# A change to a kernel

A Trainium2 kernel in raw Bass. Each change is traced through the code before it is run; then its result is given, and at the end why.

## The inputs

From the reference program:

~~~python
D_MODEL = 1024
BATCH = 1
SEQ = 512
DEPTH = 2
N_MIXERS = 2
N_A = (DEPTH + N_MIXERS - 1) // N_MIXERS
N_B = DEPTH // N_MIXERS
RWKV_HEAD = 64
RWKV_HEADS = D_MODEL // RWKV_HEAD
D_DECAY_LORA = max(32, int(round(1.8 * D_MODEL ** 0.5 / 32)) * 32)
D_AAA_LORA = max(32, int(round(1.8 * D_MODEL ** 0.5 / 32)) * 32)
D_MV_LORA = max(32, int(round(1.3 * D_MODEL ** 0.5 / 32)) * 32)
D_GATE_LORA = max(32, int(round(0.6 * D_MODEL ** 0.8 / 32)) * 32)
GN_EPS = RWKV_HEAD * 1e-5
ATT_HEADS = 16
ATT_HEAD_DIM = D_MODEL // ATT_HEADS
KV_LATENT = 128
IDX_HEADS = 8
IDX_DIM = 64
TOPK_MAX = 256
TOPK_DIV = 4
Q_BLOCK = 128
DSA_PROJ = ATT_HEADS * ATT_HEAD_DIM + KV_LATENT + IDX_HEADS * IDX_DIM + IDX_DIM + IDX_HEADS
REL_BUCKETS = 32
REL_MAX_DIST = 128
FFN_HIDDEN = -(-8 * D_MODEL // (3 * 256)) * 256
DEEPNORM_ALPHA = (2 * DEPTH) ** 0.25
DEEPNORM_BETA = (8 * DEPTH) ** -0.25
LN_EPS = 1e-5
DEPTH_2 = 1
D_CONV = D_MODEL // 2
CONV_WIDTH = 31
M_INNER = D_MODEL // 2
def setup_inputs(seed=0):
    out = dict(first_inputs(seed))
    for name, value in second_inputs(seed + 1).items():
        if name != "x":
            out[name + "_2"] = value
    return out
def setup_inputs(seed=0):
    import zlib
    import numpy as np
    out = dict(_drawn_inputs(seed))
    spreads = {}
    factors = {'rwkv_w1': 8.0,
     'rwkv_w2': 8.0,
     'rwkv_a1': 4.34,
     'rwkv_a2': 4.394,
     'rwkv_k_k': 8.0,
     'rwkv_k_a': 5.073,
     'rwkv_lnx_g': 8.0,
     'rwkv_lnx_b': 7.549,
     'dsa_kv_norm': 8.0,
     'b_ada_2': 3.035,
     'g_norm1_2': 8.0,
     'conv_dw_b_2': 8.0,
     'conv_ln_g_2': 8.0,
     'conv_ln_b_2': 8.0,
     'qk_conv_b_2': 8.0,
     'm_norm_g_2': 8.0,
     'g_norm2_2': 4.995,
     'b_rg_2': 8.0,
     'b_re_2': 7.502,
     'g_final_2': 2.756}
    for name, (base, spread) in spreads.items():
        noise = np.random.default_rng([zlib.crc32(name.encode()), seed]).standard_normal(out[name].shape)
        drawn = base * np.exp(spread * noise) if base else spread * noise
        out[name] = __import__('jax').numpy.asarray(drawn.astype(out[name].dtype))
    for name, factor in factors.items():
        out[name] = (out[name] * factor).astype(out[name].dtype)
    return out
~~~

## The kernel

This version passes the check below. Parts that the changes do not touch are left out, as marked.

~~~python
import math
from contextlib import ExitStack
import concourse.bass as bass
import numpy as np
from concourse import mybir
from concourse.alu_op_type import AluOpType as ALU
F32 = mybir.dt.float32
I32 = mybir.dt.int32
U32 = mybir.dt.uint32
F32R = mybir.dt.float32r
ACT = mybir.ActivationFunctionType
AX = mybir.AxisListType
P = 128
D = 1024
T = 512
KD = D // P
NT = T // P
HALF = 512
# ... lines 19 to 25 left out
    def link(ins):
        count[0] += 1
        ins.then_inc(sem, 1)
        engine.wait_ge(sem, count[0])
    return link
def low_half(engine, low, x, high):
    return engine.tensor_tensor(low, x, high.bitcast(F32), ALU.subtract)
# ... lines 33 to 36 left out
class Room:
    def __init__(self, nc, ctx, phase):
        self.nc, self.ctx, self.phase = nc, ctx, phase
        self.sems = []
        ctx.callback(self.clear)
    def sb(self, name, shape, dt=F32):
        return self.ctx.enter_context(self.nc.sbuf_tensor(f"{self.phase}_{name}", shape, dt))
# ... lines 44 to 51 left out
    def sem(self, name):
        sem = self.nc.alloc_semaphore(f"{self.phase}_{name}")
# ... lines 54 to 60 left out
def by_lane(vector):
    return vector.rearrange("(p k) -> p k", k=KD)
def spread(row, n=P):
    return row.rearrange("(a d) -> a d", a=1).broadcast_to([n, row.shape[0]])
def first_slice(z):
    return z[:, :].rearrange("p (a k n) -> p a k n", a=2, k=KD)
def load_first_slice(engine, stay, w_in, z_loaded):
# ... lines 68 to 74 stand in the diff
    STEADY = NF - WO_RING
    PIECE = 6 * D // PIECES
    gate = mod[5 * D:6 * D]
    x, ident, sc, sh = (stay[n] for n in ("x", "ident", "sc", "sh"))
    with ExitStack() as ctx:
        room = Room(nc, ctx, phase)
# ... lines 81 to 84 left out
        with ExitStack() as down_ctx:
            down = Room(nc, down_ctx, phase)
# ... lines 87 to 98 left out
        room.sems.append(z_loaded)
# ... lines 100 to 109 left out
        nsum_high = room.sb("nsum_high", [P, 2, PIECE], F32R)
        nbias = room.sb("nbias", [1, 2, PIECE])
        nrow = room.sb("nrow", [1, 2, PIECE])
# ... lines 113 to 119 stand in the diff
        nw_loaded = [room.sem(f"nw_loaded{i}") for i in range(2)]
        nstored = [room.sem(f"nstored{i}") for i in range(2)]
        next_w_v = next_w.rearrange("(p k) n -> p k n", k=KD)
# ... lines 123 to 125 left out
        w_in_v = w_in.rearrange("(p k) n -> p k n", k=KD)
        w_out_v = w_out.rearrange("(f p) n -> f p n", p=P)
        with nc.Block() as block:
            @block.sync
            def _(sp):
                def load_piece(p, b):
                    cols = bass.ds(p * PIECE, PIECE)
                    sp.dma_start(nw[:, b, :, :], next_w_v[:, :, cols]).then_inc(nw_loaded[b], 16)
                    sp.dma_start(nbias[:, b, :], row(next_b)[:, cols]).then_inc(nw_loaded[b], 16)
# ... lines 135 to 140 left out
                def pair(i):
                    for h in range(2):
                        if isinstance(i, int):
                            for b in range(2):
                                sp.wait_ge(s["nsum_done"], 2 * h + b + 2)
                                load_piece(2 * h + b + 2, b)
                        else:
                            sp.wait_ge(s["nsum_done"], i * 2 + (h + 4))
# ... lines 149 to 192 left out
                    nc.tensor.matmul(bank[4 + b][:, 0:PIECE], ones[:, :], nsum_low[:, b, :], start=False, stop=True).then_inc(s["n_psum"], 1)
# ... lines 194 to 239 left out
            def _(act):
# ... lines 241 to 246 left out
                def cast_in(n, h):
                    if isinstance(n, int) and n == 0:
                        act.wait_ge(z_loaded, 32)
                    else:
                        act.wait_ge(wi_loaded[h], (n // 2 if isinstance(n, int) else (n - h)) * (32 if isinstance(n, int) else 16) + 32 * h)
                    nc.scalar.copy(wi_high[h][:, :, :, :], wi[h][:, :, :, :]).then_inc(s["wi_highs"], 1)
                cast_in(0, 0)
                for k in range(KD):
                    act.wait_ge(s["xT_psum"], k + 1)
                    nc.scalar.activation(xT[:, k, :], bank[k][:, :], ACT.Identity, bias=sh[:, k:k + 1],
                                         scale=sc[:, k:k + 1]).then_inc(s["xT_done"], 1)
                act.wait_ge(s["cond_loaded"], 16)
                nc.scalar.activation(sig[:, :], cond[:, :], ACT.Sigmoid).then_inc(s["sig_done"], 1)
# ... lines 260 to 275 left out
                    pair(i, True)
                pair(PAIRS - 1, False)
# ... lines 278 to 283 stand in the diff
            def _(dve):
                link = chain(dve, s["steps"])
                nc.vector.memset(marks[:, 0:1], 0.0).then_inc(s["act_done"], 2)
                nc.vector.memset(marks[:, 2:3], 0.0).then_inc(s["nsum_done"], 1)
                nc.vector.memset(marks[:, 3:4], 0.0).then_inc(s["nrow_done"], 2)
                for i in range(2):
                    nc.vector.memset(marks[:, 4 + i:5 + i], 0.0).then_inc(nstored[i], 16)
                nc.vector.tensor_scalar(ones[:, :], ident[:, :], 0.0, 1.0, ALU.mult, ALU.add).then_inc(s["cond_done"], 1)
                def split_in(n, h):
                    dve.wait_ge(s["wi_highs"], n + 1)
                    low_half(nc.vector, wi_low[h][:, :, :, :], wi[h][:, :, :, :], wi_high[h][:, :, :, :]).then_inc(s["wi_split"], 1)
                def split_out(f):
                    slot = f % WO_RING
                    dve.wait_ge(wo_loaded[slot], f // WO_RING * 16 + 16)
# ... lines 298 to 301 left out
                    low_half(nc.vector, wo_low[slot][:, :], wo[slot][:, :], wo_high[slot][:, :]).then_inc(s["wo_split"], 1)
# ... lines 303 to 315 left out
                    nc.vector.tensor_scalar(total, nw[:, b, 0, :], cond[:, 0:1], None, ALU.mult).then_inc(s["nsteps"], 1)
# ... lines 317 to 321 left out
                    nc.vector.tensor_tensor(total[0:1, :], total[0:1, :], nbias[:, b, :], ALU.add).then_inc(s["nsum_biased"], 1)
                    dve.wait_ge(s["nsum_biased"], p + 1)
                    nc.vector.tensor_copy(nsum_high[:, b, :], total).then_inc(s["nsum_high"], 1)
# ... lines 325 to 363 left out
def deepnorm_rows(nc, dve, link, bank_of, y_psum, x, gt, y, g, b, v_loaded, st, mv, rstd, var_done, root, normed, out=None):
# ... lines 365 to 381 left out
        link(nc.vector.scalar_tensor_tensor(out=y[:, t, :], in0=y[:, t, :], scalar=mv[:, t, 0:1], in1=g[:, :], op0=ALU.subtract, op1=ALU.mult))
        nc.vector.scalar_tensor_tensor(out=out[:, t, :], in0=y[:, t, :], scalar=rstd[:, t:t + 1], in1=b[:, :], op0=ALU.mult, op1=ALU.add).then_inc(normed, 1)
HEADS = 16
# ... lines 385 to 389 left out
def rwkv_project(nc, room, buf, stay, x_in, cond_in, ada_w, ada_b, w, ident_dram):
# ... lines 391 to 393 left out
    xs_own, ident = stay["xs"], stay["ident"]
# ... lines 395 to 404 left out
    bias = room.sb("bias", [P, 2, KD])
    affine = room.sb("affine", [P, 2, KD])
    sh, sc = affine[:, 0, :], affine[:, 1, :]
# ... lines 408 to 431 left out
    bank = [room.ps(f"bank{i}", [P, HALF]) for i in range(8)]
    ident_loaded = room.sem("ident_loaded")
    x_loaded = room.sem("x_loaded")
    v_loaded = room.sem("v_loaded")
    cond_loaded = room.sem("cond_loaded")
    ada_loaded = [room.sem(f"ada_loaded{k}") for k in range(KD)]
    bias_loaded = room.sem("bias_loaded")
    sig_done = room.sem("sig_done")
    cond_done = room.sem("cond_done")
# ... lines 441 to 443 left out
    rows_loaded = room.sem("rows_loaded")
    ring_loaded = [room.sem(f"ring_loaded{i}") for i in range(2)]
    consts = room.sem("consts")
    vec_psum = room.sem("vec_psum")
    vec_done = room.sem("vec_done")
    xT_psum = room.sem("xT_psum")
    h_done = room.sem("h_done")
# ... lines 451 to 456 left out
    steps = room.sem("steps")
# ... lines 458 to 471 left out
    with nc.Block() as block:
# ... lines 473 to 591 left out
        def _(act):
# ... lines 593 to 595 left out
            for k in range(KD):
                act.wait_ge(xT_psum, k + 1)
                nc.scalar.activation(hT[:, k, 1:T + 1], bank[k][:, :], ACT.Identity, bias=sh[:, k:k + 1],
                                     scale=sc[:, k:k + 1]).then_inc(h_done, 1)
# ... lines 600 to 734 left out
def chunk_masks():
    i = np.arange(CHUNK)
    late, early = i[:, None], i[None, :]
# ... lines 738 to 743 left out
def rwkv_chunks(nc, room, buf, Y, acc, stay, ada_w, ada_b, masks_dram):
# ... lines 745 to 752 left out
    ident = stay["ident"]
# ... lines 754 to 762 left out
    S = room.sb("S", [P, 2, KD, HD])
# ... lines 764 to 1024 left out
def rwkv_finish(nc, room, buf, Y, acc, stay, next_w_in, z_loaded, x_in, mod, w, ln_g, ln_b):
    V, G, BON = buf["V"], buf["G"], buf["BON"]
    w_out = buf["AR"][:, :, :, :].rearrange("p q a t -> p q (a t)")
    x, ident, sc, sh = (stay[n] for n in ("x", "ident", "sc", "sh"))
# ... lines 1029 to 1043 left out
    bank = [room.ps(f"bank{i}", [P, HALF]) for i in range(8)]
    loaded = room.sem("loaded")
    w_loaded = room.sem("w_loaded")
    v_loaded = room.sem("v_loaded")
    affine_loaded = room.sem("affine_loaded")
# ... lines 1049 to 1055 left out
    steps = room.sem("steps")
# ... lines 1057 to 1061 left out
    y_psum = room.sem("y_psum")
    root = room.sem("root")
    var_done = room.sem("var_done")
    normed = room.sem("normed")
# ... lines 1066 to 1204 left out
def dsa(nc, stay, next_w_in, z_loaded, x_in, x_stored, mod, w, ln_g, ln_b, buckets_dram, causal_dram, rows_dram, skew_dram):
    gate = mod[2 * D:3 * D]
    x, v, ident, sc, sh = (stay[n] for n in ("x", "v", "ident", "sc", "sh"))
# ... lines 1208 to 1214 left out
    with ExitStack() as ctx:
        room = Room(nc, ctx, "dsa")
# ... lines 1217 to 1223 left out
        w_out = wq[:, :, :].rearrange("p a (k n) -> p (a k) n", n=D)
# ... lines 1225 to 1237 left out
        bias = room.sb("bias", [P, HEADS, T])
# ... lines 1239 to 1257 left out
        bank = [room.ps(f"bank{i}", [P, HALF]) for i in range(8)]
# ... lines 1259 to 1265 left out
        w_in = w["w_in"].rearrange("(p k) n -> p k n", k=KD)
# ... lines 1267 to 1280 left out
        with nc.Block() as block:
# ... lines 1282 to 1498 left out
            def _(act):
# ... lines 1500 to 1573 left out
                def root(t):
# ... lines 1575 to 1586 left out
            def _(dve):
# ... lines 1588 to 1665 left out
                dve.wait_ge(s["affine_loaded"], 32)
                link(nc.vector.tensor_scalar(sc[:, :], sc[:, :], 1.0, None, ALU.add))
                dve.wait_ge(s["x_again_loaded"], 16 * NT)
                deepnorm_rows(nc, dve, link, lambda t, j: bank[2 * (t % 3) + j], s["y_psum"], x, gt, y, g, b, (s["v_loaded"], 16 * 5), st, mv, rstd,
                              s["var_done"], s["root"], s["normed"])
D_CONV = D // 2
WIDTH = 31
QK_WIDTH = 4
WB = 256
F_ROW = 32
M_HEADS = 4
M_INNER = D // 2
# ... lines 1678 to 1683 stand in the diff
    A0, B0, Q0, V0, O0, I0, F0, GA0, GB0 = np.cumsum([0, D_CONV, D_CONV, 2 * M_INNER, M_INNER, M_INNER, M_HEADS, M_HEADS, D]).tolist()
    NV = WIDTH + 3
    with ExitStack() as ctx:
        room = Room(nc, ctx, "hyb")
        room.sems.append(x_stored)
# ... lines 1689 to 1694 left out
        u_low, u = room.shared(("u_low", [P, CQ, WIDTH - 1 + T], F32R), ("u", [P, CQ, WIDTH - 1 + T], F32))
        sga_high0, cv = room.shared(("sga_high0", [P, CQ, T], F32R), ("cv", [P, CQ, T], F32))
        qkr_low, qkr_flat = room.shared(("qkr_low", [P, KD * (QK_WIDTH - 1 + T)], F32R), ("qkr", [P, KD * (QK_WIDTH - 1 + T)], F32))
# ... lines 1698 to 1703 left out
        xn = sgb[:, :, :].rearrange("p (t a) n -> p t (a n)", t=NT)
# ... lines 1705 to 1708 left out
        w_if, w_if_low, wgt = room.shared(("w_if", [P, KD, P], F32), ("w_if_low", [P, KD, P], F32R), ("wgt", [P, 2, T], F32))
        KOFF = [ks * T - P * (ks * (ks - 1) // 2) for ks in range(NT)]
        w_if_high, pm = room.shared(("w_if_high", [P, KD, P], F32R), ("pm", [P, 2, KOFF[3] + P], F32))
        rows1 = pm[0:NV, 0, 0:D_CONV]
        rows2 = pm[0:QK_WIDTH + 1, 1, 0:2 * M_INNER]
        vec1 = room.sb("vec1", [P, CQ, NV])
        vec2 = room.sb("vec2", [P, KD, QK_WIDTH + 1])
# ... lines 1716 to 1722 left out
        norm_g = room.sb("norm_g", [P, M_INNER])
        upto = room.sb("upto", [P, P])
        pick = room.sb("pick", [M_HEADS, M_HEADS, P])
# ... lines 1726 to 1738 stand in the diff
        wb_loaded = [room.sem(f"wb_loaded{i}") for i in range(3)]
        w_in = w["w_in"].rearrange("(p k) n -> p k n", k=KD)
        parts = [("b", B0, 2), ("a", A0, 2), ("q", Q0, 2), ("k", Q0 + HALF, 2), ("v", V0, 2), ("o", O0, 2), ("ga", GA0, 4), ("gb", GB0, 4)]
        blocks = [(name, c0 + i * WB, i) for name, c0, n in parts for i in range(n)]
        jobs = [(n, q) for n, (name, _, _) in enumerate(blocks) for q in range(NT if name in "vo" else 2)]
# ... lines 1744 to 1754 left out
        w_conv = wr[:, 0, :].rearrange("p (q n) -> p q n", q=CQ)
        w_mout, w_mout_low = (v[:, 1, :].rearrange("p (q n) -> p q n", q=CQ) for v in (wr, wr_low))
        w_out = [w_out0[:, :, :], qkr_flat[:, 0:KD * HALF].rearrange("p (q n) -> p q n", q=KD)]
        w_out_low = [hT_low[:, :, :], qkr_low[:, 0:KD * HALF].rearrange("p (q n) -> p q n", q=KD)]
# ... lines 1759 to 1765 stand in the diff
                sp.dma_start(upto[:, :], upto_dram).then_inc(s["c_loaded"], 16)
                sp.dma_start(pick[:, :, :], pick_dram).then_inc(s["c_loaded"], 16)
                sp.wait_ge(s["if_zeroed"], 1)
                for row, c0 in ((0, I0), (F_ROW, F0)):
                    sp.dma_start(w_if[:, :, row:row + M_HEADS], w_in[:, :, c0:c0 + M_HEADS]).then_inc(s["if_loaded"], 16)
                for n, (_, c0, _) in enumerate(blocks):
                    m = before_in_buffer(n)
                    if m is not None:
                        sp.wait_ge(s["job_done"], jobs_through[m])
                    sp.dma_start(wb[wb_at[n]][:, :, :], w_in[:, :, c0:c0 + WB]).then_inc(wb_loaded[wb_at[n]], 16)
                sp.wait_ge(s["job_done"], len(jobs))
                sp.dma_start(w_conv, w["w_conv_out"].rearrange("(q p) n -> p q n", p=P)).then_inc(s["wc_loaded"], 16)
                sp.dma_start(w_mout, w["w_m_out"].rearrange("(q p) n -> p q n", p=P)).then_inc(s["wm_loaded"], 16)
                sp.wait_ge(s["qkc_done"], KD)
                for j in range(2):
                    sp.dma_start(w_out[j], w["w_out"].rearrange("(q p) n -> p q n", p=P)[:, :, j * HALF:(j + 1) * HALF]).then_inc(s["wo_loaded"], 16)
                for t in range(NT):
                    sp.dma_start(x[:, t, :], x_in[t * P:(t + 1) * P, :]).then_inc(s["x_again_loaded"], 16)
                sp.wait_ge(s["normed"], 2 * NT)
# ... lines 1785 to 1810 stand in the diff
                pe.wait_ge(s["if_split"], 1)
                for k in range(KD):
                    pe.wait_ge(s["h_split"], k + 1)
                    last = matmul_halves(nc, bank[4][:, :], (w_if_high[:, k, :], w_if_low[:, k, :]), (hT_high[:, k, :], hT_low[:, k, :]),
                                         start=(k == 0), stop=(k == KD - 1))
                last.then_inc(s["if_psum"], 1)
                def project(n):
# ... lines 1818 to 1822 left out
                    elif n == EARLY:
# ... lines 1824 to 1894 left out
                for n in range(KD):
# ... lines 1896 to 1899 left out
                    last.then_inc(s["y_psum"], 1)
                    if n == 5:
                        for t in range(NT):
                            pe.wait_ge(s["hm_done"], t + 1)
                            for q in range(CQ):
                                last = nc.tensor.transpose(bank[4 + q][:, t * P:(t + 1) * P], hm[:, t, q * P:(q + 1) * P], ident[:, :])
                        last.then_inc(s["hmT_psum"], 1)
                for n in range(KD):
                    pe.wait_ge(s["ya_done"], KD + n - 3)
                    for q in range(CQ):
# ... lines 1910 to 1913 left out
                        last = matmul_halves(nc, bank[n % 4][:, :], (wm_high[:, q, cols], w_mout_low[:, q, cols]),
                                             (hmT_high[:, q, :], hmT_low[:, q, :]), start=(q == 0), stop=(q == CQ - 1))
                    last.then_inc(s["y_psum"], 1)
                for i, t in enumerate(LAST_TILES):
                    toks = slice(t * P, (t + 1) * P)
                    if t == 0:
                        pe.wait_ge(s["ya_done"], 2 * KD)
                    for j in range(2):
# ... lines 1922 to 1925 left out
                            last = matmul_halves(nc, bank[2 * t + j][:, :], (sga_high[n][:, toks], sga_low[:, n, toks]),
                                                 (w_out_high[j][:, n, :], w_out_low[j][:, n, :]), start=(n == 0), stop=(n == KD - 1))
# ... lines 1928 to 1933 stand in the diff
                act.dma_start(pm[0:QK_WIDTH, 1, 0:2 * M_INNER], w["qk_conv_w"]).then_inc(s["rows_loaded"], 16)
                act.dma_start(pm[QK_WIDTH:QK_WIDTH + 1, 1, 0:2 * M_INNER], w["qk_conv_b"].rearrange("(a n) -> a n", a=1)).then_inc(s["rows_loaded"], 16)
# ... lines 1936 to 1949 stand in the diff
                for n, row in enumerate((0, F_ROW)):
                    nc.scalar.activation(gates[:, n, :], bank[4][row:row + M_HEADS, :], ACT.Identity, bias=bif[:, n:n + 1]).then_inc(s["if_taken"], 1)
                act.wait_ge(s["abs_done"], 1)
                nc.scalar.activation(gates[:, 3, :], gates[:, 3, :], ACT.Exp, scale=-1.0).then_inc(s["exp_done"], 1)
                act.wait_ge(s["exp_done"], 1)
                nc.scalar.activation(gates[:, 3, :], gates[:, 3, :], ACT.Ln, bias=1.0).then_inc(s["ln_done"], 1)
                def take(n):
# ... lines 1957 to 1966 left out
                    elif name in "qk":
                        i = (0 if name == "q" else 4) + at
                        nc.scalar.activation(qk[:, i, :], src[:, :], ACT.Identity, bias=vec2[:, i, QK_WIDTH:QK_WIDTH + 1],
                                             scale=vec2[:, i, QK_WIDTH - 1:QK_WIDTH])
# ... lines 1971 to 1992 left out
                for h in range(M_HEADS):
                    for ks in range(NT):
# ... lines 1995 to 1997 left out
                        nc.scalar.activation(part, part, ACT.Exp, scale=-1.0).then_inc(s["w_exp"], 1)
# ... lines 1999 to 2001 left out
                nc.scalar.activation(rs[:, :], rs[:, :], ACT.Sqrt).then_inc(s["rs_root"], 1)
                act.wait_ge(s["mvar_done"], 1)
                nc.scalar.activation(rstd[:, :], rstd[:, :], ACT.Sqrt).then_inc(s["mroot"], 1)
                for q in range(CQ):
                    act.wait_ge(s["cen_done"], CQ + q + 1)
                    nc.scalar.activation(cv[:, q, :], cv[:, q, :], ACT.Silu, bias=vec1[:, q, WIDTH + 2:WIDTH + 3],
                                         scale=vec1[:, q, WIDTH + 1:WIDTH + 2]).then_inc(s["u_done"], 1)
                act.wait_ge(s["wm_loaded"], 16)
                act.wait_ge(s["s_psum"], NT * M_HEADS)
                for q in range(CQ):
                    nc.scalar.copy(wm_high[:, q, :], w_mout[:, q, :]).then_inc(s["wm_highs"], 1)
                act.wait_ge(s["hmT_psum"], 1)
                for q in range(CQ):
                    nc.scalar.copy(hmT[:, q, :], bank[4 + q][:, :]).then_inc(s["hmT_done"], 1)
                def take_out(j, i):
                    part = slice(2 * i, 2 * i + 2)
                    nc.scalar.copy(w_out_high[j][:, part, :], w_out[j][:, part, :]).then_inc(s["wo_highs"], 1)
                act.wait_ge(s["wo_loaded"], 32)
                act.wait_ge(s["y_psum"], KD)
                for i in range(PAIRS):
                    take_out(0, i)
                for n in range(KD):
                    act.wait_ge(s["ya_done"], KD + n + 1)
# ... lines 2025 to 2062 stand in the diff
                link(nc.vector.tensor_scalar(gates[:, 1, :], gates[:, 1, :], 0.0, None, ALU.min))
                dve.wait_ge(s["ln_done"], 1)
                link(nc.vector.tensor_tensor(gates[:, 1, :], gates[:, 1, :], gates[:, 3, :], ALU.subtract))
# ... lines 2066 to 2150 left out
                        nc.vector.tensor_scalar(part, src[:, at:at + M_DIM], den[:, i:i + 1], None, ALU.mult).then_inc(s["num_taken"], 1)
# ... lines 2152 to 2170 left out
                        nc.vector.tensor_tensor(part[:, 0:P], part[:, 0:P], upto[:, :], ALU.mult).then_inc(s["pm_done"], 1)
# ... lines 2172 to 2185 left out
                nc.vector.tensor_scalar(rstd[:, :], mv[:, :, 1:2].rearrange("p n a -> p (n a)"), LN_EPS, None, ALU.add).then_inc(s["mvar_done"], 1)
# ... lines 2187 to 2198 left out
                    nc.vector.tensor_tensor(hm[:, t, :], hm[:, t, :], o[:, t, :], ALU.mult).then_inc(s["hm_done"], 1)
# ... lines 2200 to 2213 left out
                    nc.vector.tensor_tensor(sga[:, n, :], sga[:, n, :], bank[n % 4][:, :], ALU.mult).then_inc(s["ya_done"], 1)
# ... lines 2215 to 2231 left out
                    nc.vector.tensor_tensor(sga[:, n, :], sga[:, n, :], sgb[:, n, :], ALU.add).then_inc(s["ya_done"], 1)
# ... lines 2233 to 2244 left out
                        nc.vector.tensor_tensor(x[:, t, c], x[:, t, c], xn_row(qk, t, c), ALU.add).then_inc(s["normed"], 1)
# ... lines 2246 to 2274 left out
def moe(nc, stay, mod, w, earlier_dram, numbers_dram, empty_dram, desc_dram, h_dram, table_dram, ys_dram, out):
    with ExitStack() as ctx:
# ... lines 2277 to 2291 left out
        with ExitStack() as inner:
            combine(nc, Room(nc, inner, "comb"), stay["x"], mod, w["g_final"], ys_dram, weight, out)
def route(nc, room, stay, mod, w, earlier_dram, numbers_dram, empty_dram, desc_dram, h_dram, table_dram,
          weight, units, raw, loaded, w_views):
    shift, scale = mod[3 * D:4 * D], mod[4 * D:5 * D]
    x, ident = stay["x"], stay["ident"]
    h = room.sb("h", [P, NT, D])
    xn = room.sb("xn", [P, NT, D])
    lanes = room.sb("lanes", [P, 3, KD])
    hT = room.sb("hT", [P, KD, T])
    w_r = room.sb("w_r", [P, KD, ROUTES])
    b_r = room.sb("b_r", [P, ROUTES])
# ... lines 2304 to 2310 stand in the diff
    slot = room.sb("slot", [P, PICKS, NT], I32)
    desc = room.sb("desc", [P, PER_GROUP + GROUPS + UNITS])
# ... lines 2313 to 2330 left out
    ends = room.sb("ends", [P, EXPERTS])
    starts = room.sb("starts", [P, EXPERTS])
# ... lines 2333 to 2339 stand in the diff
    COUNTING = desc[:, PER_GROUP + GROUPS:PER_GROUP + GROUPS + UNITS]
    def along(v, n):
# ... lines 2342 to 2344 left out
    with nc.Block() as block:
        @block.sync
        def _(sp):
            for dst, src in ((earlier[:, :], earlier_dram), (numbers[:, :, :, :], numbers_dram), (desc[:, :], desc_dram)):
                sp.dma_start(dst, src).then_inc(s["c_loaded"], 16)
            sp.dma_start(w_r[:, :, 0:GROUPS], w["w_rg"].rearrange("(p k) n -> p k n", k=KD)).then_inc(s["r_loaded"], 16)
            sp.dma_start(w_r[:, :, GROUPS:ROUTES], w["w_re"].rearrange("(p k) n -> p k n", k=KD)).then_inc(s["r_loaded"], 16)
# ... lines 2352 to 2354 left out
            for t in range(NT):
                sp.wait_ge(s["h_done"], t + 1)
                sp.dma_start(h_dram[t * P:(t + 1) * P, :], h[:, t, :]).then_inc(s["h_stored"], 16)
            sp.wait_ge(s["h_stored"], 16 * NT)
        @block.gpsimd
        def _(pool):
            pool.dma_start(table_dram, empty_dram).then_inc(s["table_empty"], 16)
            pool.wait_ge(s["table_empty"], 16)
            pool.wait_ge(s["slots_done"], 1)
            pool.wait_ge(s["c_loaded"], 16 * 3)
# ... lines 2365 to 2370 left out
        def _(pe):
            pe.wait_ge(s["xn_done"], NT)
            for k in range(KD):
                for t in range(NT):
                    last = nc.tensor.transpose(bank[k][:, t * P:(t + 1) * P], xn[:, t, k:D:KD], ident[:, :])
                last.then_inc(s["hT_psum"], 1)
            pe.wait_ge(s["hT_done"], KD)
            pe.wait_ge(s["r_loaded"], 32)
            for t in range(NT):
                for k in range(KD):
                    last = nc.tensor.matmul(bank[t][:, 0:ROUTES], hT[:, k, t * P:(t + 1) * P], w_r[:, k, :], start=(k == 0), stop=(k == KD - 1))
                last.then_inc(s["lg_psum"], 1)
            pe.wait_ge(s["picks_done"], 1)
            pe.wait_ge(s["ones_done"], 1)
            pe.wait_ge(s["c_loaded"], 16 * 3)
            for n in range(NT):
                nc.tensor.matmul(bank[5][:, (n + 1) * EXPERTS:(NT + 1) * EXPERTS].rearrange("p (t e) -> p t e", e=EXPERTS), ones[:, :], any_pick[:, 0:NT - n, :],
                                 start=(n == 0), stop=False, skip_group_check=True)
            nc.tensor.matmul(bank[5][:, 0:NT * EXPERTS].rearrange("p (t e) -> p t e", e=EXPERTS), earlier[:, :], any_pick[:, :, :],
# ... lines 2390 to 2395 stand in the diff
            act.dma_start(gn[:, :], spread(w["g_norm"])).then_inc(s["v_loaded"], 16)
# ... lines 2397 to 2404 stand in the diff
                act.wait_ge(s["hT_psum"], k + 1)
                nc.scalar.activation(hT[:, k, :], bank[k][:, :], ACT.Identity, scale=lanes[:, 0, k:k + 1], bias=lanes[:, 2, k:k + 1]).then_inc(s["hT_done"], 1)
            act.wait_ge(s["exp_in"], 1)
            nc.scalar.activation(gexp[:, :, :], gexp[:, :, :], ACT.Exp).then_inc(s["exp_done"], 1)
            act.wait_ge(s["e2_in"], 1)
            nc.scalar.activation(weight[:, 1, :], weight[:, 1, :], ACT.Exp).then_inc(s["e2_done"], 1)
        @block.vector
        def _(dve):
# ... lines 2413 to 2421 stand in the diff
                ts(xn[:, t, :], x[:, t, :], ssq[:, t:t + 1], None, ALU.mult).then_inc(s["xn_done"], 1)
            dve.wait_ge(s["lanes_loaded"], 16 * 3)
            nc.vector.scalar_tensor_tensor(out=lanes[:, 0, :], in0=lanes[:, 0, :], scalar=1.0, in1=lanes[:, 1, :], op0=ALU.add, op1=ALU.mult).then_inc(s["lanes_done"], 1)
            dve.wait_ge(s["v_loaded"], 16 * 3)
            link(nc.vector.scalar_tensor_tensor(out=mul[:, :], in0=mul[:, :], scalar=1.0, in1=gn[:, :], op0=ALU.add, op1=ALU.mult))
            for t in range(NT):
                link(nc.vector.scalar_tensor_tensor(out=h[:, t, :], in0=x[:, t, :], scalar=ssq[:, t:t + 1], in1=mul[:, :], op0=ALU.mult, op1=ALU.mult))
                tt(h[:, t, :], h[:, t, :], add[:, :], ALU.add).then_inc(s["h_done"], 1)
            dve.wait_ge(s["b_loaded"], 16 * 2)
            for t in range(NT):
                dve.wait_ge(s["lg_psum"], t + 1)
                link(tt(lg[:, t, :], bank[t][:, 0:ROUTES], b_r[:, :], ALU.add))
            dve.wait_ge(s["c_loaded"], 16 * 3)
# ... lines 2435 to 2441 left out
            tt(gexp[:, :, :], lgg, along(gmax[:, :], GROUPS), ALU.subtract).then_inc(s["exp_in"], 1)
            first_of(goh[:, :, :], lgg, gmax[:, :], DESC4, GROUPS, cand[:, :, 0:GROUPS])
            dve.wait_ge(s["exp_done"], 1)
# ... lines 2445 to 2495 left out
def experts(nc, room, raw, low, loaded, w_views, stay, h_dram, table_dram, ys_dram, units):
# ... lines 2497 to 2505 left out
    ident = stay["ident"]
# ... lines 2507 to 2536 left out
    with nc.Block() as block:
# ... lines 2538 to 2554 left out
        def _(pool):
            def fetch(i, h):
# ... lines 2557 to 2709 left out
def combine(nc, room, x, mod, g_final, ys_dram, weight, out):
# ... lines 2711 to 2713 left out
    ssq = room.sb("ssq", [P, NT])
    eps = room.sb("eps", [P, 1])
# ... lines 2716 to 2718 left out
    with nc.Block() as block:
# ... lines 2720 to 2737 left out
        def _(act):
            def root(t):
# ... lines 2740 to 2751 left out
        def _(dve):
# ... lines 2753 to 2761 left out
            nc.vector.memset(eps[:, :], RMS_EPS).then_inc(s["eps_done"], 1)
            dve.wait_ge(s["v_loaded"], 32)
# ... lines 2764 to 2774 left out
def two_blocks(nc, a, out):
# ... lines 2776 to 2779 left out
    mods = [inside(f"mod_{m}", (6 * D,)) for m in range(3)]
    spill = [inside(f"spill_{n}", (T, D)) for n in range(2)]
    spilled = [nc.alloc_semaphore(f"spilled_{n}") for n in range(2)]
    with ExitStack() as ctx:
        room = Room(nc, ctx, "stay")
        names = ("xs", "acc", "v", "h_high", "x")
        stay = dict(zip(names, room.shared(("xs", [P, KD, T], F32), ("acc", [P, 4 * D], F32), ("v", [P, NT, D], F32),
# ... lines 2787 to 2793 stand in the diff
        w["r_k"] = w["r_k"].rearrange("h n -> (h n)")
        rwkv(nc, stay, a["ffn_w_in"][0], z_loaded[0], a["x"][0], a["c"][0], a["ada_w"][0], a["ada_b"][0], mods[0], w, a["ln_g"][0, 0], a["ln_b"][0, 0], a["ident"], a["masks"])
        swiglu(nc, "ffn0", stay, z_loaded[0], mods[0], a["ffn_w_in"][0], a["ffn_w_out"][0], a["ln_g"][0, 1], a["ln_b"][0, 1], spill[0], spilled[0],
               a["c"][0], a["ada_w"][1], a["ada_b"][1], mods[1], True)
        w = first("w_in:dsa_w_in", "kv_norm:dsa_kv_norm", "w_uk:dsa_w_uk", "w_uv:dsa_w_uv", "w_out:dsa_w_out")
        w["rel_bias"] = a["rel_bias"]
# ... lines 2800 to 2806 stand in the diff
        hybrid(nc, stay, spill[1], spilled[1], mods[2], w, a["upto"], a["picks"])
        w = first("g_norm:g_norm2_2", "w_rg:w_rg_2", "b_rg:b_rg_2", "w_re:w_re_2", "b_re:b_re_2", "w_e_gate:w_e_gate_2",
                  "w_e_up:w_e_up_2", "w_e_down:w_e_down_2")
        w["g_final"] = a["g_final_2"]
        moe(nc, stay, mods[2], w, a["earlier"], a["numbers"], a["empty"], a["desc"], inside("moe_rows", (T, D)),
            inside("slot_tokens", (SLOTS, 2), I32), inside("expert_rows", (PICKS * T, D)), out[0])
def kernel(**inputs):
# ... lines 2814 to 2816 left out
    arrays.update(ident=np.eye(P, dtype=np.float32), masks=chunk_masks(), buckets=distance_buckets(), causal=causal_block(),
# ... lines 2818 to 2825 left out
~~~

## The check

Each version is built for the chip and then run in the instruction-level simulator with its race detector on. The run must end, and the outputs must be finite and agree with the reference within bounds. A version can fail by a data race, a semaphore race, a deadlock, NaN or inf, wrong values, a read of memory that it has not written, or a refusal by the build. The simulator fills memory that was never written with NaN and refuses most reads of bytes that still belong to an earlier tile.

## Change 1, to the kernel above

~~~diff
--- before.py
+++ after.py
@@ -68,7 +68,7 @@
     for part in range(2):
         engine.dma_start(first_slice(stay["z"])[:, part, :, :],
                          w_in.rearrange("(p k) n -> p k n", k=KD)[:, :, part * FFN:part * FFN + P]).then_inc(z_loaded, 16)
-def swiglu(nc, phase, stay, z_loaded, mod, w_in, w_out, ln_g, ln_b, x_out, x_stored, next_cond, next_w, next_b, next_mod, fetch):
+def swiglu(nc, phase, stay, z_loaded, mod, w_in, w_out, ln_g, ln_b, x_out, x_stored, next_cond, next_w, next_b, next_mod, fetch, squares=None):
     PAIRS = NF // 2
     PIECES = NF + 2
     WO_RING = 4
@@ -113,7 +113,7 @@
         bank = [room.ps(f"bank{i}", [P, HALF]) for i in range(8)]
         names = """v_loaded affine_loaded gt_loaded xT_psum xT_done xT_split hidden sil_done act_done down_used
                    y_psum steps root var_done normed wi_highs wi_split wo_gated wo_highs wo_split act_steps
-                   cond_loaded sig_done cond_done nsteps nsum_done n_psum nrow_done nsum_biased nsum_high"""
+                   cond_loaded sig_done cond_done nsteps nsum_done n_psum nrow_done nsum_biased nsum_high squared"""
         s = {n: room.sem(n) for n in names.split()}
         wi_loaded = [room.sem(f"wi_loaded{i}") for i in range(2)]
         wo_loaded = [room.sem(f"wo_loaded{i}") for i in range(WO_RING)]
@@ -278,6 +278,11 @@
                 for t in range(NT):
                     act.wait_ge(s["var_done"], t + 1)
                     nc.scalar.activation(rstd[:, t:t + 1], mv[:, t, 1:2], ACT.Sqrt).then_inc(s["root"], 1)
+                    if squares is not None and t:
+                        act.wait_ge(s["normed"], t)
+                        if t > 1:
+                            act.wait_ge(s["squared"], t - 1)
+                        nc.scalar.activation(stay["z"][:, 0:D], x[:, t - 1, :], ACT.Square, accum_out=squares[:, t - 1:t]).then_inc(s["squared"], 1)
                 for b in range(2):
                     act.wait_ge(nstored[b], 16 + 16 * (PIECES // 2))
             @block.vector
@@ -1678,6 +1683,7 @@
 M_DIM = M_INNER // M_HEADS
 CQ = D_CONV // P
 RMS_EPS = 1e-6
+LAST_TILES = (2, 3, 0, 1)
 def hybrid(nc, stay, x_in, x_stored, mod, w, upto_dram, pick_dram):
     shift, scale, gate = (mod[n * D:(n + 1) * D] for n in range(3))
     x, hT_high, ident, sc, sh = (stay[n] for n in ("x", "h_high", "ident", "sc", "sh"))
@@ -1726,13 +1732,13 @@
         ones = room.sb("ones", [P, P])
         gn = room.sb("gn", [P, KD])
         gt = room.sb("gt", [P, D])
-        ssq = room.sb("ssq", [P, NT])
+        ssq, ssq_next, eps = stay["squares"], stay["squares_next"], stay["eps"]
         rs = room.sb("rs", [P, T])
         bank = [room.ps(f"bank{i}", [P, HALF]) for i in range(8)]
-        names = """rows_loaded c_loaded v_loaded if_loaded wc_loaded wm_loaded wo_loaded ssq_done root xn_done vec_psum vec_done xT_psum h_done
+        names = """rows_loaded c_loaded v_loaded if_loaded wc_loaded wm_loaded wo_loaded last_squared eps_done root xn_done affine_loaded affine_done vec_psum vec_done xT_psum h_done
                    job_done act_took glu_done qkc_done qk_done cv_done mean_psum cen_done sq_done var_psum var_in rs_root u_done
                    if_psum if_taken abs_done exp_done ln_done g_done m_done em_done cols_psum cols_done gb_psum s_psum dist_done w_exp
-                   pm_done num_psum num_taken mvar_done mroot hm_done hmT_psum hmT_done y_psum ya_done steps psteps normed
+                   pm_done num_psum num_taken mvar_done mroot hm_done hmT_psum hmT_done y_psum ya_done steps psteps normed squared
                    if_zeroed if_high if_split h_split wb_highs wb_split x_again_loaded
                    wm_highs wm_split hmT_high hmT_split wo_highs wo_split sga_high ya_split"""
         s = {n: room.sem(n) for n in names.split()}
@@ -1759,7 +1765,6 @@
         PAIRS = KD // 2
         w_out_high = [wr_low[:, 0, :].rearrange("p (k n) -> p k n", k=KD), wo_high1[:, :, :]]
         sga_high = [v[:, q, :] for v in (sga_high0, sga_high1) for q in range(CQ)]
-        LAST_TILES = (2, 3, 0, 1)
         with nc.Block() as block:
             @block.sync
             def _(sp):
@@ -1785,26 +1790,27 @@
             @block.gpsimd
             def _(pool):
                 nc.gpsimd.memset(w_if[:, :, :], 0.0).then_inc(s["if_zeroed"], 1)
-                pool.dma_start(sc[:, :], by_lane(scale)).then_inc(s["v_loaded"], 16)
-                pool.dma_start(sh[:, :], by_lane(shift)).then_inc(s["v_loaded"], 16)
-                pool.dma_start(gn[:, :], by_lane(w["g_norm"])).then_inc(s["v_loaded"], 16)
+                pool.dma_start(sc[:, :], by_lane(scale)).then_inc(s["affine_loaded"], 16)
+                pool.dma_start(sh[:, :], by_lane(shift)).then_inc(s["affine_loaded"], 16)
+                pool.dma_start(gn[:, :], by_lane(w["g_norm"])).then_inc(s["affine_loaded"], 16)
                 for n in range(2):
                     pool.dma_start(bif[:, n:n + 1], w["b_if"][n * M_HEADS:(n + 1) * M_HEADS].rearrange("(h a) -> h a", a=1)).then_inc(s["v_loaded"], 16)
                 pool.dma_start(gt[:, :], spread(gate)).then_inc(s["v_loaded"], 16)
                 pool.dma_start(norm_g[:, :], spread(w["m_norm_g"])).then_inc(s["v_loaded"], 16)
             @block.tensor
             def _(pe):
-                pe.wait_ge(s["rows_loaded"], 16 * 6)
-                pe.wait_ge(s["c_loaded"], 16 * 2)
-                for q in range(CQ):
-                    nc.tensor.transpose(bank[7][:, q * NV:(q + 1) * NV], rows1[:, q * P:(q + 1) * P], ident[0:NV, 0:NV])
-                n = QK_WIDTH + 1
-                for q in range(KD):
-                    last = nc.tensor.transpose(bank[7][:, CQ * NV + q * n:CQ * NV + (q + 1) * n], rows2[:, q * P:(q + 1) * P], ident[0:n, 0:n])
-                last.then_inc(s["vec_psum"], 1)
-                pe.wait_ge(s["vec_done"], 2)
                 pe.wait_ge(s["xn_done"], NT)
                 for k in range(KD):
+                    if k == KD - 1:
+                        pe.wait_ge(s["rows_loaded"], 16 * 6)
+                        pe.wait_ge(s["c_loaded"], 16 * 2)
+                        for q in range(CQ):
+                            nc.tensor.transpose(bank[3][:, q * NV:(q + 1) * NV], rows1[:, q * P:(q + 1) * P], ident[0:NV, 0:NV])
+                        n = QK_WIDTH + 1
+                        for q in range(KD):
+                            last = nc.tensor.transpose(bank[3][:, CQ * NV + q * n:CQ * NV + (q + 1) * n], rows2[:, q * P:(q + 1) * P], ident[0:n, 0:n])
+                        last.then_inc(s["vec_psum"], 1)
+                        pe.wait_ge(s["vec_done"], 1)
                     for t in range(NT):
                         last = nc.tensor.transpose(bank[(k + 4) % 8][:, t * P:(t + 1) * P], xn[:, t, k:D:KD], ident[:, :])
                     last.then_inc(s["xT_psum"], 1)
@@ -1928,6 +1934,10 @@
                         last.then_inc(s["y_psum"], 1)
             @block.scalar
             def _(act):
+                nc.scalar.activation(xn[:, NT - 1, :], x[:, NT - 1, :], ACT.Square, accum_out=ssq[:, NT - 1:NT]).then_inc(s["last_squared"], 1)
+                act.wait_ge(s["last_squared"], 1)
+                act.wait_ge(s["eps_done"], 1)
+                nc.scalar.activation(ssq[:, :], ssq[:, :], ACT.Sqrt, scale=1.0 / D, bias=eps[:, :]).then_inc(s["root"], 1)
                 act.dma_start(pm[0:WIDTH, 0, 0:D_CONV], w["conv_dw_w"]).then_inc(s["rows_loaded"], 16)
                 for n, name in enumerate(("conv_dw_b", "conv_ln_g", "conv_ln_b")):
                     act.dma_start(pm[WIDTH + n:WIDTH + n + 1, 0, 0:D_CONV], w[name].rearrange("(a n) -> a n", a=1)).then_inc(s["rows_loaded"], 16)
@@ -1936,14 +1946,14 @@
                 def take_high(n):
                     act.wait_ge(wb_loaded[wb_at[n]], 16 * loads_of(n))
                     nc.scalar.copy(wb_high[n % 2][:, :, :], wb[wb_at[n]][:, :, :]).then_inc(s["wb_highs"], 1)
-                act.wait_ge(s["ssq_done"], NT)
-                nc.scalar.activation(ssq[:, :], ssq[:, :], ACT.Sqrt).then_inc(s["root"], 1)
-                act.wait_ge(s["vec_done"], 2)
-                act.wait_ge(s["if_loaded"], 32)
-                nc.scalar.copy(w_if_high[:, :, :], w_if[:, :, :]).then_inc(s["if_high"], 1)
+                act.wait_ge(s["affine_done"], 1)
                 for k in range(KD):
                     act.wait_ge(s["xT_psum"], k + 1)
                     nc.scalar.activation(hT[:, k, :], bank[(k + 4) % 8][:, :], ACT.Identity, bias=sh[:, k:k + 1], scale=sc[:, k:k + 1]).then_inc(s["h_done"], 1)
+                    if k == 3:
+                        act.wait_ge(s["if_loaded"], 32)
+                        nc.scalar.copy(w_if_high[:, :, :], w_if[:, :, :]).then_inc(s["if_high"], 1)
+                act.wait_ge(s["vec_done"], 1)
                 for n in range(2):
                     take_high(n)
                 act.wait_ge(s["if_psum"], 1)
@@ -2025,38 +2035,43 @@
                     nc.scalar.copy(sga_high[n], sga[:, n, :]).then_inc(s["sga_high"], 1)
                     if n % 2:
                         take_out(1, n // 2)
+                for i, t in enumerate(LAST_TILES[0:NT - 1]):
+                    act.wait_ge(s["normed"], 2 * i + 2)
+                    nc.scalar.activation(stay["z"][:, 0:D], x[:, t, :], ACT.Square, accum_out=ssq_next[:, t:t + 1]).then_inc(s["squared"], 1)
+                    act.wait_ge(s["squared"], i + 1)
+                    nc.scalar.activation(ssq_next[:, t:t + 1], ssq_next[:, t:t + 1], ACT.Sqrt, scale=1.0 / D, bias=eps[:, :])
             @block.vector
             def _(dve):
                 link = chain(dve, s["steps"])
+                nc.vector.memset(eps[:, :], RMS_EPS).then_inc(s["eps_done"], 1)
                 nc.vector.memset(ones[:, :], 1.0)
                 nc.vector.memset(u[:, :, 0:WIDTH - 1], 0.0)
                 nc.vector.memset(qkr[:, :, 0:QK_WIDTH - 1], 0.0)
                 link(nc.vector.memset(v[:, :, :, M_DIM:M_DIM + 1], 1.0))
-                for t in range(NT):
-                    link(nc.vector.tensor_tensor_reduce(xn[:, t, :], x[:, t, :], x[:, t, :], 1.0, 0.0, ALU.mult, ALU.add, ssq[:, t:t + 1]))
-                    nc.vector.tensor_scalar(ssq[:, t:t + 1], ssq[:, t:t + 1], 1.0 / D, RMS_EPS, ALU.mult, ALU.add).then_inc(s["ssq_done"], 1)
                 dve.wait_ge(s["root"], 1)
                 link(nc.vector.reciprocal(ssq[:, :], ssq[:, :]))
                 for t in range(NT):
                     nc.vector.tensor_scalar(xn[:, t, :], x[:, t, :], ssq[:, t:t + 1], None, ALU.mult).then_inc(s["xn_done"], 1)
-                dve.wait_ge(s["v_loaded"], 16 * 7)
-                dve.wait_ge(s["vec_psum"], 1)
-                link(nc.vector.tensor_copy(vec1[:, :, :].rearrange("p q n -> p (q n)"), bank[7][:, 0:CQ * NV]))
-                nc.vector.tensor_copy(vec2[:, :, :].rearrange("p q n -> p (q n)"), bank[7][:, CQ * NV:CQ * NV + KD * (QK_WIDTH + 1)]).then_inc(s["vec_done"], 1)
-                nc.vector.scalar_tensor_tensor(out=sc[:, :], in0=sc[:, :], scalar=1.0, in1=gn[:, :], op0=ALU.add, op1=ALU.mult).then_inc(s["vec_done"], 1)
+                dve.wait_ge(s["affine_loaded"], 16 * 3)
+                nc.vector.scalar_tensor_tensor(out=sc[:, :], in0=sc[:, :], scalar=1.0, in1=gn[:, :], op0=ALU.add, op1=ALU.mult).then_inc(s["affine_done"], 1)
                 def low(n):
                     dve.wait_ge(s["wb_highs"], n + 1)
                     low_half(nc.vector, wb_low[wb_at[n]][:, :, :], wb[wb_at[n]][:, :, :], wb_high[n % 2][:, :, :]).then_inc(s["wb_split"], 1)
                 dve.wait_ge(x_stored, 16 * NT)
-                dve.wait_ge(s["if_high"], 1)
-                low_half(nc.vector, w_if_low[:, :, :], w_if[:, :, :], w_if_high[:, :, :]).then_inc(s["if_split"], 1)
                 for k in range(KD):
+                    if k == 4:
+                        dve.wait_ge(s["v_loaded"], 16 * 4)
+                        dve.wait_ge(s["vec_psum"], 1)
+                        link(nc.vector.tensor_copy(vec1[:, :, :].rearrange("p q n -> p (q n)"), bank[3][:, 0:CQ * NV]))
+                        nc.vector.tensor_copy(vec2[:, :, :].rearrange("p q n -> p (q n)"), bank[3][:, CQ * NV:CQ * NV + KD * (QK_WIDTH + 1)]).then_inc(s["vec_done"], 1)
+                        dve.wait_ge(s["if_high"], 1)
+                        low_half(nc.vector, w_if_low[:, :, :], w_if[:, :, :], w_if_high[:, :, :]).then_inc(s["if_split"], 1)
                     dve.wait_ge(s["h_done"], k + 1)
                     link(nc.vector.tensor_copy(hT_high[:, k, :], hT[:, k, :]))
                     low_half(nc.vector, hT_low[:, k, :], hT[:, k, :], hT_high[:, k, :]).then_inc(s["h_split"], 1)
                 low(0)
                 low(1)
-                dve.wait_ge(s["vec_done"], 2)
+                dve.wait_ge(s["vec_done"], 1)
                 dve.wait_ge(s["if_taken"], 2)
                 nc.vector.scalar_tensor_tensor(out=gates[:, 3, :], in0=gates[:, 1, :], scalar=-1.0, in1=gates[:, 1, :],
                                                op0=ALU.mult, op1=ALU.max).then_inc(s["abs_done"], 1)
@@ -2304,7 +2319,8 @@
     mul = room.sb("mul", [P, D])
     add = room.sb("add", [P, D])
     gn = room.sb("gn", [P, D])
-    ssq = room.sb("ssq", [P, NT])
+    ssq, eps = stay["squares_next"], stay["eps"]
+    late = LAST_TILES[NT - 1]
     earlier = room.sb("earlier", [P, P])
     ones = room.sb("ones", [P, P])
     numbers = room.sb("numbers", [P, PICKS, NT, 2], I32)
@@ -2333,7 +2349,7 @@
     before = room.sb("before", [1, UNITS, EXPERTS])
     u_exp = room.sb("u_exp", [1, 3, UNITS])
     bank = [room.ps(f"bank{i}", [P, HALF]) for i in range(8)]
-    names = """c_loaded lanes_loaded lanes_done v_loaded b_loaded r_loaded ssq_done root xn_done h_done h_stored table_empty hT_psum hT_done lg_psum exp_in exp_done
+    names = """c_loaded lanes_loaded lanes_done v_loaded b_loaded r_loaded last_squared root xn_done h_done h_stored table_empty hT_psum hT_done lg_psum exp_in exp_done
                e2_in e2_done picks_done rank_psum slots_done scattered steps ones_done"""
     s = {n: room.sem(n) for n in names.split()}
     DESC8, DESC4 = desc[:, 0:PER_GROUP], desc[:, PER_GROUP:PER_GROUP + GROUPS]
@@ -2390,6 +2406,9 @@
                              start=False, stop=True, skip_group_check=True).then_inc(s["rank_psum"], 1)
         @block.scalar
         def _(act):
+            nc.scalar.activation(h[:, late, :], x[:, late, :], ACT.Square, accum_out=ssq[:, late:late + 1]).then_inc(s["last_squared"], 1)
+            act.wait_ge(s["last_squared"], 1)
+            nc.scalar.activation(ssq[:, late:late + 1], ssq[:, late:late + 1], ACT.Sqrt, scale=1.0 / D, bias=eps[:, :]).then_inc(s["root"], 1)
             for n, row in enumerate((scale, w["g_norm"], shift)):
                 act.dma_start(lanes[:, n, :], by_lane(row)).then_inc(s["lanes_loaded"], 16)
             act.dma_start(mul[:, :], spread(scale)).then_inc(s["v_loaded"], 16)
@@ -2397,8 +2416,6 @@
             act.dma_start(add[:, :], spread(shift)).then_inc(s["v_loaded"], 16)
             act.dma_start(b_r[:, 0:GROUPS], spread(w["b_rg"])).then_inc(s["b_loaded"], 16)
             act.dma_start(b_r[:, GROUPS:ROUTES], spread(w["b_re"])).then_inc(s["b_loaded"], 16)
-            act.wait_ge(s["ssq_done"], NT)
-            nc.scalar.activation(ssq[:, :], ssq[:, :], ACT.Sqrt).then_inc(s["root"], 1)
             act.wait_ge(s["lanes_loaded"], 16 * 3)
             act.wait_ge(s["lanes_done"], 1)
             for k in range(KD):
@@ -2413,9 +2430,6 @@
             link = chain(dve, s["steps"])
             tt, ts = nc.vector.tensor_tensor, nc.vector.tensor_scalar
             nc.vector.memset(ones[:, :], 1.0).then_inc(s["ones_done"], 1)
-            for t in range(NT):
-                link(nc.vector.tensor_tensor_reduce(h[:, t, :], x[:, t, :], x[:, t, :], 1.0, 0.0, ALU.mult, ALU.add, ssq[:, t:t + 1]))
-                ts(ssq[:, t:t + 1], ssq[:, t:t + 1], 1.0 / D, RMS_EPS, ALU.mult, ALU.add).then_inc(s["ssq_done"], 1)
             dve.wait_ge(s["root"], 1)
             link(nc.vector.reciprocal(ssq[:, :], ssq[:, :]))
             for t in range(NT):
@@ -2787,7 +2801,8 @@
                                            ("h_high", [P, KD, T], F32R), ("x", [P, NT, D], F32))))
         stay.update(zip(("z", "z_r"), room.shared(("z", [P, 2 * KD * P], F32), ("z_r", [P, 2 * KD * P], F32R))))
         z_loaded = [nc.alloc_semaphore(f"z_loaded{n}") for n in range(2)]
-        stay.update(ident=room.sb("ident", [P, P]), sc=room.sb("sc", [P, KD]), sh=room.sb("sh", [P, KD]))
+        stay.update(ident=room.sb("ident", [P, P]), sc=room.sb("sc", [P, KD]), sh=room.sb("sh", [P, KD]),
+                    squares=room.sb("squares", [P, NT]), squares_next=room.sb("squares_next", [P, NT]), eps=room.sb("eps", [P, 1]))
         w = first("mu:rwkv_mu", "rkv:rwkv_w_rkv", "w0:rwkv_w0", "w1:rwkv_w1", "w2:rwkv_w2", "a0:rwkv_a0", "a1:rwkv_a1", "a2:rwkv_a2",
                   "g1:rwkv_g1", "g2:rwkv_g2", "k_k:rwkv_k_k", "k_a:rwkv_k_a", "r_k:rwkv_r_k", "lnx_g:rwkv_lnx_g", "lnx_b:rwkv_lnx_b",
                   "w_out:rwkv_w_out")
@@ -2800,7 +2815,7 @@
         dsa(nc, stay, a["ffn_w_in"][1], z_loaded[1], spill[0], spilled[0], mods[1], w, a["ln_g"][1, 0], a["ln_b"][1, 0], a["buckets"], a["causal"],
             inside("bias_rows", (HEADS, SKEW)), inside("bias_skewed", (HEADS * P * SKEW,)))
         swiglu(nc, "ffn1", stay, z_loaded[1], mods[1], a["ffn_w_in"][1], a["ffn_w_out"][1], a["ln_g"][1, 1], a["ln_b"][1, 1], spill[1], spilled[1],
-               a["c_2"][0], a["w_ada_2"][0], a["b_ada_2"][0], mods[2], False)
+               a["c_2"][0], a["w_ada_2"][0], a["b_ada_2"][0], mods[2], False, stay["squares"])
         w = first("g_norm:g_norm1_2", "w_in:w_in_2", "b_if:b_if_2", "conv_dw_w:conv_dw_w_2", "conv_dw_b:conv_dw_b_2",
                   "conv_ln_g:conv_ln_g_2", "conv_ln_b:conv_ln_b_2", "w_conv_out:w_conv_out_2", "qk_conv_w:qk_conv_w_2",
                   "qk_conv_b:qk_conv_b_2", "m_norm_g:m_norm_g_2", "w_m_out:w_m_out_2", "w_out:w_out_2")
~~~

### Trace

1. Hunks, in order.
- `swiglu` gains `squares` and a semaphore `squared`; its ScalarE tail squares `x[:, t - 1, :]` into `stay["z"][:, 0:D]` and accumulates `squares[:, t - 1:t]`.
- `LAST_TILES` moves to module level.
- `hybrid` takes `ssq`, `ssq_next` and `eps` from `stay`; semaphores `last_squared`, `eps_done`, `affine_loaded`, `affine_done` and `squared` are added, and `ssq_done` goes.
- The pool DMAs of sc/sh/gn move to `affine_loaded`.
- The PE transposes of `rows1`/`rows2` move from before the xT loop, bank 7, to k = 7, bank 3.
- ScalarE gets a square and a root at its head; the copy into `w_if_high` moves to k = 3.
- ScalarE gets squares and roots at the tail of `hybrid`.
- VectorE loses its sum of squares, and its vec1/vec2 copies and `w_if_low` move to k = 4.
- `route` squares only tile `late` = 1.
- `two_blocks` allocates `squares`, `squares_next` and `eps` and passes `squares` to ffn1.

2. swiglu tail. At t = 0 nothing is added. At t = 1 the code waits `normed` >= 1 and squares tile 0. At t = 2 it waits `normed` >= 2 and `squared` >= 1, then reuses `z`. At t = 3 it waits 3 and 2 and squares tile 2. Could the wait on `normed` cycle with VectorE? `normed` = t needs the roots of tiles 0..t-1, which ScalarE has already issued. It would cycle only if VectorE demanded later roots first, and those lines (365 to 381) are left out. The old data in `z` was used by the up projection, which `y_psum`, then `var_done`, should follow; the wi lines are left out too. Nothing printed shows a fault.

3. Head of `hybrid`. ScalarE squares tile 3 into `xn[:, 3, :]`, waits `last_squared` >= 1 and `eps_done` >= 1, then takes the root of sum/D + eps over all four columns. Columns 0 to 2 come from ffn1 and column 3 from here, so each has a writer. VectorE waits `root` before the reciprocal and before writing xn. `xn` is a view of `sgb`. Might the early VectorE memsets of `u` or `v` share its bytes? Their zeros and ones have to survive the later xn writes in the old version as well, so an alias is excluded by use.

4. Counts. `affine_loaded` gets 3 DMAs = 48 and the wait is 16 * 3. `v_loaded` now gets bif twice, gt and norm_g = 64, and the wait is 16 * 4. `vec_done` reaches 1, and the printed waits ask 1. ScalarE reads bif only after `vec_done` >= 1, which VectorE posts after `v_loaded` >= 64.

5. PSUM banks. k = 0..3 go to banks 4..7, k = 4..6 to banks 0..2, k = 7 to bank 3. The vector transposes use 4 * 34 + 8 * 5 = 176 fp32 columns of bank 3, inside one bank. PE waits `vec_done` >= 1 before the k = 7 transposes overwrite it, which orders VectorE's reads.

6. Is there a cycle? PE runs k = 0..6, then waits `rows_loaded` >= 96, `c_loaded` and `vec_done`. VectorE at k = 4 waits `vec_psum` with h tiles 0..3 handled; it then posts `vec_done` and waits `if_high`. ScalarE posts `if_high` after k = 3, waiting only on `if_loaded`. All of these can advance, so this part has no deadlock.

7. Moved write of `w_if_high`. Its allocation is `w_if_high, pm = room.shared(("w_if_high", [P, KD, P], F32R), ("pm", ...))`. Does `shared` mean the same bytes? Its body is left out, but its uses say so. `x` and `h_high` come from one `room.shared`, and VectorE waits `x_stored` before writing `hT_high`; `x` is also loaded a second time near the end.

8. Byte extents. `w_if_high` is 8 * 128 = 1024 floats, bytes 0..4095 per partition. KOFF[3] = 1536 - 384 = 1152, so `pm` has rows of 1280 floats. `rows1 = pm[0:NV, 0, 0:D_CONV]` is bytes 0..2047 on partitions 0..33, wholly within `w_if_high`. `rows2` begins at byte 5120, outside it.

9. What orders the two users? Removed from ScalarE: `act.wait_ge(s["vec_done"], 2)` before `nc.scalar.copy(w_if_high...)`. That wait put the copy after PE's reads of `rows1`. Now at k = 3 ScalarE has passed `affine_done` >= 1, `xT_psum` >= 4 and `if_loaded` >= 32. `xT_psum` = 4 is posted by PE's k = 3 transposes, while the read `nc.tensor.transpose(bank[3][...], rows1[...], ...)` is issued later, at PE's k = 7. `if_loaded` comes from SP and says nothing about PE. `act.wait_ge(s["vec_done"], 1)` now stands after the whole k loop, behind the copy.

10. Could some other path order them? PE's read waits `rows_loaded`, `c_loaded` and `xn_done`, none posted after the ScalarE copy, so the copy is not ordered before the read either. The six row DMAs are issued by ScalarE earlier, but issuing is not landing; the Trainium skill (DMA: Bandwidth & Descriptors) names the completion semaphore as the ordering a kernel author has, and ScalarE waits no `rows_loaded` before the copy in the printed lines. The DMA writes into `rows1` and the copy's writes are thus unordered too. If the copy lands first, the transposes pick up w_if values as convolution weights; if a DMA lands late, `w_if_high` is damaged.

11. VectorE's read of `w_if_high` waits `if_high`, but that protects only the copy's consumer. Its own wait on `vec_psum` does not hold ScalarE back.

12. Tail of `hybrid`. ScalarE waits `normed` >= 2, 4, 6 for tiles 2, 3, 0, with `squared` waits between reuses of `z` and before each root. VectorE's loop order is left out; PE posts `y_psum` in `LAST_TILES` order. `route` then handles tile 1, and `root` precedes the reciprocal of all columns. `h[:, 1, :]` is scratch until VectorE writes it after `root`.

13. Weighing. The unordered accesses to the `w_if_high`/`pm` bytes are present on every schedule: ScalarE's write against PE's read of `rows1`, and against the row DMAs. Wrong values could follow, but the race detector should meet the conflict first, inside the opening of `hybrid`. The remaining risks rest on lines not printed. The forecast is a data race.

Verdict before the run: it fails with a data race (chance of passing: 4 in 100).

### Result

The version failed with a data race.

~~~text
RaceCondition: Single-core race (core 0)
WRITE(hyb_w_if_high) without proper synchronization with prior op WRITE(hyb_pm) that updates hyb_rows_loaded to 16, but this WRITE only waited on hyb_rows_loaded >= 0 since its last clear or decrement (32 increments before that are not counted). The prior op is SDMA packets on HWDGE queue of Activation (qActDynamicHW) engines 0 (#49 on engine 0).
Prior Instruction I-13810 : ACT DMACopy out=[dt.float32@hyb_pm_set:[[2560, 31], [1, 512]]] in=[dt.float32@in_conv_dw_w_2_set:[[512, 31], [1, 512]]] queue=qActDynamicHW mode=Copy oob_is_err=True cce_op=AluOpType.bypass single_packet=False ant_dge_precooked=True  update:S[hyb_rows_loaded]+=16
Current Instruction I-13826 : ACT TensorCopy wait:S[hyb_if_loaded]>=32 out=[dt.float32r@hyb_w_if_high_set:[[1024, 128], [1, 1024]]] in=[dt.float32@hyb_w_if_set:[[1024, 128], [1, 1024]]]  update:S[hyb_if_high]++1
~~~

## Trying a fix

Steps 9 and 10 found it: I-13826 copies into `hyb_w_if_high` having waited `hyb_if_loaded` >= 32, but `hyb_rows_loaded` >= 0, against I-13810's 31-row DMA into `hyb_pm`. The copy needs `vec_psum` >= 1, which follows both the landed rows and PE's reads; `rows_loaded` alone misses the reads.

~~~diff
--- before.py
+++ after.py
@@ -1952,4 +1952,5 @@
                     nc.scalar.activation(hT[:, k, :], bank[(k + 4) % 8][:, :], ACT.Identity, bias=sh[:, k:k + 1], scale=sc[:, k:k + 1]).then_inc(s["h_done"], 1)
                     if k == 3:
+                        act.wait_ge(s["vec_psum"], 1)
                         act.wait_ge(s["if_loaded"], 32)
                         nc.scalar.copy(w_if_high[:, :, :], w_if[:, :, :]).then_inc(s["if_high"], 1)
~~~

PE waits `rows_loaded` >= 96 and posts `vec_psum` with its last row transpose, so the copy follows every row DMA and read. The new wait closes no printed cycle: PE reaches those transposes without needing ScalarE's later work, and VectorE then posts `vec_done` before waiting `if_high`. What remains is a second fault that this early stop hid, in the scratch squares at the tail of `hybrid` or in `route`; the printed counts make that unlikely. Chance of passing: 87 in 100.

The patched version passed the check.

The run confirms that the wait on `vec_psum` ends the reported race and that no later fault trips the check; the patched version was not run on a chip. The patch cures the fault and keeps the copy ahead of ScalarE's k = 4. It puts the copy, and with it ScalarE's k = 4 to 7, behind PE's row transposes. Behind the `vec_done` wait after the loop, the copy would need no new wait.

## Why change 1 failed

The deciding rule is in the Trainium skill's DMA page: the completion semaphore orders a DMA, and having issued it does not. Before the change, PE's `rows_loaded` >= 96, VectorE's `vec_psum` wait and ScalarE's `vec_done` >= 2 formed the chain in front of the copy. A chip could be harmed too: w_if values may be transposed as convolution weights, or a late DMA may damage `w_if_high`.

The trace in hindsight. The forecast was right. Steps 8 to 10 decided it, and they hold. The message bears out step 7's inference that `w_if_high` and `pm` share bytes. The patched version keeps the rest of the change and passed, so the questions raised in steps 2, 3, 6 and 12 did not trip the check. Steps 2 and 12 leaned on left-out lines (365 to 381, the wi lines, VectorE's tail order), and step 3 closed the `sgb` alias by its use in the old kernel rather than by an allocation line.

To carry over. When a copy is moved ahead of a removed wait and its destination shares bytes with a staging buffer, check that the engine still waits on something that follows both the staging DMAs' completion and their last reader, even if that engine issued the DMAs itself.
